# A change to a kernel

A Trainium2 kernel in raw Bass. Each change is traced through the code before it is run; then its result is given, and at the end why.

## The inputs

From the reference program:

~~~python
D_MODEL = 1024
BATCH = 1
SEQ = 2048
DEPTH = 1
DEC_BATCH = 8
DEC_SEQ = 1
PAST_LEN = 16384
PAGE_SIZE = 128
D_A = D_MODEL // 2
D_B = D_MODEL // 2
D_MIX = D_A + D_B
N_POOL = 4
POOL_WINDOWS = (2, 4, 8, 16)
POOL_GC = D_A // N_POOL
POOL_BUF = max(POOL_WINDOWS) - 1
HEAD_DIM = 128
N_HEADS_B = D_B // HEAD_DIM
D_QKV = 3 * D_B
CONV_K = 4
GDN_CHUNK = 64
D_IN = 2 * D_A + D_QKV + D_B + 2 * N_HEADS_B
EPS = 1e-6
kernel_name = 'hybrid_pool_gdn_decoder_step'
_drawn_inputs = setup_inputs
def setup_inputs(seed: int = 0) -> dict:
    key = jax.random.key(seed)
    ks = jax.random.split(key, 20)
    def nrm(k, shape, s):
        return jax.random.normal(k, shape, jnp.float32) * s
    dt = jnp.exp(jax.random.uniform(ks[16], (DEPTH, N_HEADS_B), jnp.float32, math.log(1e-3), math.log(1e-1)))
    return {
        'x_prompt': nrm(ks[0], (BATCH, SEQ, D_MODEL), 1.0),
        'x_sample': nrm(ks[1], (DEC_BATCH, DEC_SEQ, D_MODEL), 1.0),
        'c_prompt': nrm(ks[2], (BATCH, D_MODEL), 1.0),
        'c_sample': nrm(ks[3], (DEC_BATCH, D_MODEL), 1.0),
        'state_pool': nrm(ks[4], (DEPTH, DEC_BATCH, POOL_BUF, D_A), 1.0),
        'state_conv': nrm(ks[5], (DEPTH, DEC_BATCH, CONV_K - 1, D_QKV), 1.0),
        'state_ssm': nrm(ks[6], (DEPTH, DEC_BATCH, N_HEADS_B, HEAD_DIM, HEAD_DIM), 0.05),
        'w_ada': nrm(ks[7], (DEPTH, D_MODEL, 3 * D_MODEL), 0.1 * D_MODEL ** -0.5),
        'b_ada': nrm(ks[8], (DEPTH, 3 * D_MODEL), 0.01),
        'pre_norm_w': 1.0 + nrm(ks[9], (DEPTH, D_MODEL), 0.05),
        'post_norm_w': 1.0 + nrm(ks[10], (DEPTH, D_MODEL), 0.05),
        'w_in': nrm(ks[11], (DEPTH, D_MODEL, D_IN), D_MODEL ** -0.5),
        'conv_w': nrm(ks[12], (DEPTH, CONV_K, D_QKV), CONV_K ** -0.5),
        'pool_w': nrm(ks[13], (DEPTH, N_POOL, POOL_GC, POOL_GC), POOL_GC ** -0.5),
        'pool_scale': 1.0 + nrm(ks[14], (DEPTH, D_A), 0.05),
        'a_log': jnp.log(jax.random.uniform(ks[15], (DEPTH, N_HEADS_B), jnp.float32, 1.0, 16.0)),
        'dt_bias': dt + jnp.log(-jnp.expm1(-dt)),
        'o_norm_w': 1.0 + nrm(ks[17], (DEPTH, HEAD_DIM), 0.05),
        'w_out': nrm(ks[18], (DEPTH, D_MIX, D_MODEL), D_MIX ** -0.5),
    }
def setup_inputs(seed=0):
    import zlib
    import numpy as np
    out = dict(_drawn_inputs(seed))
    spreads = {}
    factors = {'post_norm_w': 8.0, 'pool_scale': 8.0, 'o_norm_w': 8.0}
    for name, (base, spread) in spreads.items():
        noise = np.random.default_rng([zlib.crc32(name.encode()), seed]).standard_normal(out[name].shape)
        drawn = base * np.exp(spread * noise) if base else spread * noise
        out[name] = __import__('jax').numpy.asarray(drawn.astype(out[name].dtype))
    for name, factor in factors.items():
        out[name] = (out[name] * factor).astype(out[name].dtype)
    return out
~~~

## The kernel

This version passes the check below. Parts that the changes do not touch are left out, as marked.

~~~python
from contextlib import ExitStack
import concourse.bass as bass
from concourse import mybir
F32 = mybir.dt.float32
F32R = mybir.dt.float32r
BF16 = mybir.dt.bfloat16
ALU = mybir.AluOpType
ACT = mybir.ActivationFunctionType
AX = mybir.AxisListType
P = 128
DM = 1024
KT = DM // P
SEQ = 2048
BT = 512
NB = SEQ // BT
C = 128
NC = BT // C
H = 4
NQ = 12
NG = 4
# ... lines 21 to 24 left out
ZB, ZA, UA, OUT = 12, 16, 20, 24
EPS = 1e-6
LEVELS = (2, 4, 8, 16, 32, 64)
NL = len(LEVELS)
# ... lines 29 to 34 stand in the diff
        self.sem, self.per, self.step = sem, per, step
        self.credit = per if credit is None else credit
# ... lines 37 to 45 left out
def slot_plan():
    out, n = [], 0
    for k in range(SLOTS):
# ... lines 49 to 51 left out
        out.append((r if r < NC else None, p, r - 1 if r > 0 and q is not None else None, q,
                    list(range(n, upto))))
# ... lines 54 to 59 stand in the diff
SAMPLE_SLOT = {"conv": 2, "square": 4, "root": 5, "delta": 9, "rows": 11, "mean": 12, "gate": 38, "pool": 54,
# ... lines 61 to 76 stand in the diff
        if t == 6:
            jobs.append(("sg", 0))
    jobs.append(("sb", 0))
    for slot, (c, p, sc, q, thirds) in enumerate(PLAN):
# ... lines 81 to 85 left out
        if c is not None:
# ... lines 87 to 92 left out
            elif p % 2:
                jobs.append(("w", c * NL + (p - 3) // 2))
            else:
                lv = (p - 4) // 2
                if lv < NL - 1:
# ... lines 98 to 109 stand in the diff
        jobs.append(("sop", m))
    jobs += [("yt", 7), ("sgt", 0), ("sgt", 1), ("syt", 0), ("syt", 1)]
    return jobs
JOBS = psum_jobs()
JOB_AT = {job: n for n, job in enumerate(JOBS)}
def sample_plan_steps():
# ... lines 116 to 120 left out
    for slot, (c, p, sc, q, thirds) in enumerate(PLAN):
        out += [f"pj{12 + n // 3}" for n in thirds if n < 36 and n % 3 == 0]
        for name, at in SAMPLE_SLOT.items():
            if at == slot:
                out += steps.get(name, [])
    return out
def sample_out_steps():
    out = []
    for m in range(9):
        out += [f"pj{OUT + m}"] if m < 8 else []
        out += ["krow"] if m == 0 else []
        out += [f"se{m - 1}", f"sn{m - 1}"] if m else []
        out += ["gr0", "gr1"] if m == 8 else []
    return out
SAMPLE_STEPS = {
    "pe": ["hs"] + [f"{kind}{n}" for kind, n in JOBS if kind in SAMPLE_JOBS],
# ... lines 137 to 141 left out
def layer_kernel(nc, a):
    ctx = ExitStack()
    with ctx:
# ... lines 145 to 151 left out
        def event(name, per, step=1, credit=None):
            return Event(ctx.enter_context(nc.semaphore(name)), per, step, credit)
        def chain(name, per, *steps):
            shared = ctx.enter_context(nc.semaphore(name))
            return [Event(shared, per, at=i, turns=len(steps)) for i in range(len(steps))]
        def sem(name):
            return ctx.enter_context(nc.semaphore(name))
        KB = 1024
        ra = region("region_a", 32 * KB)
        cq = over("cq", ra, 0, [P, NQ, BT])
        mtb = over("mtb", ra, 24 * KB, [P, 2, H, C])
        yv = over("yv", ra, 28 * KB, [P, 2, H, C])
        yhi = over("yhi", ra, 0, [P, KT, BT], F32R)
        ylo = over("ylo", ra, 16 * KB, [P, KT, BT], F32R)
# ... lines 166 to 168 left out
        ub = over("ub", rb, 8 * KB, [P, H, C])
        ve = over("ve", rb, 10 * KB, [P, H, C])
        ao = over("ao", rb, 12 * KB, [P, H, C])
# ... lines 172 to 174 left out
        y32 = over("y32", rc, 0, [P, KT, BT])
# ... lines 176 to 239 left out
        oss = sb("oss", [P, H]); on0 = sb("on0", [P, H]); on = sb("on", [P, H])
# ... lines 241 to 246 left out
        pj = over("pj", rf, 3072, [P, 24, NS])
# ... lines 248 to 263 left out
        def bank(kind, n=0):
            return ring[JOB_AT[kind, n] % BANKS]
        def heads(t):
            return t[:, :].rearrange("p (h c) -> p h c", h=H)
        def bc(col, n=C):
            return col.unsqueeze(2).to_broadcast([P, H, n])
# ... lines 270 to 293 left out
        sk_0, sk_f, odb_0, ry_0, ry_f, ftab_f = chain(
            "pool_factors", 1, "sk_0", "sk_f", "odb_0", "ry_0", "ry_f", "ftab_f")
        tanh_f, z_f = event("tanh_f", 8), event("z_f", 8)
        u_f, u_in, u_out, u_add, win_f = (event("u_f", 4), event("u_in", 4), event("u_out", 4),
                                          event("u_add", 10), event("win_f", 4))
        pooled_f, ya_f = event("pooled_f", 4), event("ya_f", 4)
        kt_f, gb_in, d_e, x_0 = (event(n, NC) for n in ("kt_f", "gb_in", "d_e", "x_0"))
# ... lines 301 to 312 stand in the diff
        per_job = {"gates": 1, "gt": 1, "gc": 1, "ss": 8, "pool": 4, "w": NC * NL, "xx": NC * (NL - 1), "yy": NC * NL,
                   "yt": 8, "xf": 8}
        job = {kind: event("job_" + kind, per_job.get(kind, NC)) for kind in dict.fromkeys(k for k, _ in JOBS)}
        reader = {"gates": [g_c], "gt": [g_y, g_t], "gc": [gc_f], "ss": [ss_ev], "pool": [ya_f], "kt": [kt_f], "vt": [rv_f],
# ... lines 317 to 329 left out
        def done(who, step):
            return sample_sem[who], SAMPLE_STEPS[who].index(step) + 1
# ... lines 332 to 341 left out
        def bank_free(eng, it, kind, n=0, *needs):
# ... lines 343 to 464 left out
        def _(act):
# ... lines 466 to 486 left out
            def tile(it, t):
                act.wait_ge(*proj(it, t))
                if t < NQ:
                    act.wait_ge(*conv(it, t - 2))
                    act.wait_ge(*hist_out(it, t - 2))
                    nc.scalar.activation(raw[:, t % 2, CK - 1:], acc[t % 2][:], ACT.Copy).then_inc(raw_f.sem, 1)
                elif t < UA:
                    z = t - ZB
                    if z == 0:
                        act.wait_ge(*job["ss"](it, 7))
                        act.wait_ge(*job["ss"](it, 6))
                    act.wait_ge(*z_f(it, z - 2))
                    nc.scalar.activation(tmpa[:, t % 2], acc[t % 2][:], ACT.Tanh, scale=0.5).then_inc(tanh_f.sem, 1)
                elif t < OUT:
                    g = t - UA
                    act.wait_ge(*pooled_f(it, g - 2))
                    act.wait_ge(*u_out(it, g - 2))
                    nc.scalar.activation(ubuf[:, g % 2, PB:], acc[t % 2][:], ACT.Copy).then_inc(u_f.sem, 1)
                else:
# ... lines 506 to 511 stand in the diff
                    act.wait_ge(*proj(it, -1))
# ... lines 513 to 521 left out
            def block_of(it, last=False):
# ... lines 523 to 529 stand in the diff
                                             ACT.Tanh, scale=0.5).then_inc(g_t.sem, 1)
# ... lines 531 to 554 left out
                act.wait_ge(*yb_f(it, -1))
                nc.scalar.activation(eg[:], gcs[:], ACT.Exp).then_inc(g_eg.sem, 1)
# ... lines 557 to 564 stand in the diff
                    if c is not None and p == 0:
                        act.wait_ge(*job["kt"](it, c))
                        act.wait_ge(*job["su"](it, c - 2)) if c >= 2 else act.wait_ge(*yr_f(it, -1))
                        nc.scalar.activation(ktok[:, c % 2], heads(bank("kt", c)), ACT.Copy).then_inc(kt_f.sem, 1)
                        act.wait_ge(*d_2(it, c))
                        nc.scalar.activation(dcy[:], dcy[:], ACT.Exp).then_inc(d_e.sem, 1)
                    elif c is not None and p == 2:
                        act.wait_ge(*job["xt"](it, c))
                        act.wait_ge(*job["w"](it, c * NL - 1))
                        nc.scalar.activation(xv[:], heads(bank("xt", c)), ACT.Copy).then_inc(x_0.sem, 1)
                    if q == 1 and sc is not None:
                        act.wait_ge(*job["u"](it, sc))
                        act.wait_ge(*ve_f(it, sc - 1))
                        act.wait_ge(*job["mv"](it, sc - 1)) if sc else act.wait_ge(*yr_f(it, -1))
# ... lines 579 to 585 stand in the diff
                                act.wait_ge(*xsq(it, -1))
# ... lines 587 to 608 stand in the diff
                        front_h(act, it, m)
                if not last:
                    split_hi(it, NW)
                for t in range(4):
                    act.wait_ge(*ytok_f(it, 7))
                    act.wait_ge(*ry_0(it, -1))
# ... lines 615 to 628 left out
        def front_lo(dve, it, m):
            dve.wait_ge(*h_hi(it, m))
            nc.vector.tensor_tensor(hlo[:, m], htmp[:, m % 2], hhi[:, m].bitcast(F32), ALU.subtract).then_inc(h_lo.sem, 1)
# ... lines 632 to 638 stand in the diff
            nc.vector.memset(ones[:], 1.0)
# ... lines 640 to 650 left out
            nc.vector.tensor_tensor(mod[:, 0:16], spare[0][:, 0:144].rearrange("p (m s) -> p m s", m=16),
                                    bada[:, 0:16].unsqueeze(2).to_broadcast([P, 16, 1 + NS]), ALU.add).then_inc(s_pre, 1)
# ... lines 653 to 675 left out
            for m in range(2):
                cols = slice(m * BT, (m + 1) * BT)
# ... lines 678 to 687 left out
            def convolve(it, t):
# ... lines 689 to 692 left out
                nc.vector.tensor_scalar(cacc[:, t % 2], r[:, 0:BT], cw[:, t, 0:1], None, ALU.mult).then_inc(conv_a.sem, 1)
# ... lines 694 to 698 left out
            def stat(it, t):
                dve.wait_ge(*job["ss"](it, t))
                if t == 0:
# ... lines 702 to 707 stand in the diff
                dve.wait_ge(*tanh_f(it, z))
                if z == 0:
                    dve.wait_ge(*y_out(it, -1))
                nc.vector.scalar_tensor_tensor(out=yk, in0=tmpa[:, t % 2], scalar=1.0, in1=acc[t % 2][:],
                                               op0=ALU.add, op1=ALU.mult).then_inc(z_f.sem, 1)
            def sample_tile(it, t):
                dve.wait_ge(*done("pe", f"sp{t}"))
                if t == 0:
                    dve.wait_ge(*h_lo(it, -1))
                if t >= OUT:
                    nc.vector.tensor_copy(hs[:, t - OUT], bank("sp", t)[:, 0:NS]).then_inc(*step("dve", f"pj{t}"))
                else:
                    nc.vector.tensor_copy(pj[:, t], bank("sp", t)[:, 0:NS]).then_inc(*step("dve", f"pj{t}"))
            def sample_slot(it, slot):
# ... lines 722 to 786 left out
                    nc.vector.tensor_tensor(dl[:, 1], dl[:, 1], rk[:, 1], ALU.mult).then_inc(*s("on"))
# ... lines 788 to 790 left out
                if slot == SAMPLE_SLOT["pool"]:
                    for g in range(NG):
                        w = 2 << g
                        nc.vector.tensor_reduce(pls[:, g], pbuf[:, PB - (w - 1):PB, g].rearrange("p j s -> p s j"), AX.X,
                                                ALU.add).then_inc(*s(f"pl{g}"))
                    after("pl3")
                    nc.vector.tensor_tensor(pls[:], pls[:], pj[:, 20:24], ALU.add).then_inc(*s("pl4"))
                    after("pl4")
                    for g in range(NG):
                        nc.vector.scalar_tensor_tensor(out=pls[:, g], in0=pls[:, g], scalar=1.0 / (2 << g), in1=pj[:, 20 + g],
                                                       op0=ALU.mult, op1=ALU.subtract).then_inc(*s(f"pl{5 + g}"))
# ... lines 802 to 807 left out
                                                       op1=ALU.mult).then_inc(*s("yma" if g == 3 else f"ym{g}"))
            def sample_out(it, m):
                def s(name):
                    return step("dve", name)
                if m < 8:
                    if m == 0:
                        dve.wait_ge(*done("pe", "sp23"))
                    sample_tile(it, OUT + m)
                if m == 0:
                    dve.wait_ge(*proj(it, OUT - 1))
                    dve.wait_ge(*done("dve", "drow"))
                    nc.vector.tensor_tensor(krow[:], drow[:, 0].unsqueeze(1).to_broadcast([32, 32, P]),
                                            ident[0:32, 0:32].unsqueeze(2).to_broadcast([32, 32, P]), ALU.mult).then_inc(*s("krow"))
                if m >= 1:
# ... lines 822 to 826 left out
                    nc.vector.tensor_tensor(ssm[:, r], ssm[:, r], heads(bank("sop", r)), ALU.add).then_inc(*s(f"sn{r}"))
                if m == 8:
                    dve.wait_ge(sm_x, 32)
                    for e in range(2):
                        dve.wait_ge(*done("pe", f"sgt{e}"))
                        nc.vector.tensor_tensor(gr8[:, e * 512:(e + 1) * 512], bank("sgt", e)[0:NS, :],
# ... lines 833 to 843 stand in the diff
                        nc.vector.tensor_tensor(ga[:], bank("gt")[:, 0:32].rearrange("p (c e) -> p c e", c=NC)[:, :, 4:8],
                                                vec[:, DTB:DTB + 4].unsqueeze(1).to_broadcast([P, NC, H]), ALU.add
                                                ).then_inc(g_y.sem, 1)
                        dve.wait_ge(*g_t(it, 0))
# ... lines 848 to 854 stand in the diff
                                                       op1=ALU.add).then_inc(g_sp.sem, 1)
                        dve.wait_ge(*g_sp(it, 0))
                        dve.wait_ge(*job["gc"](it, -1))
# ... lines 858 to 864 stand in the diff
# ... lines 865 to 867 left out
                        nc.vector.tensor_tensor(gd[:], gcs[:, 1], gcs[:, 0], ALU.subtract).then_inc(g_d.sem, 1)
# ... lines 869 to 895 left out
                nc.vector.tensor_scalar(kk1[:], ssb[:, 0:4].rearrange("p h c -> p c h"), EPS, None, ALU.add).then_inc(k_1.sem, 1)
# ... lines 897 to 901 left out
# ... lines 902 to 907 stand in the diff
                            zmul(it, t)
                        if last and n % 3 == 0 and t < OUT:
                            sample_tile(it, t)
                        if n % 3 == 2 and UA <= t - 1 < OUT:
# ... lines 912 to 914 left out
                            nc.vector.scalar_tensor_tensor(out=pooled[:, g % 2], in0=win[:, g % 2, PB:],
                                                           scalar=1.0 / (2 << g), in1=ubuf[:, g % 2, PB:],
                                                           op0=ALU.mult, op1=ALU.subtract).then_inc(pooled_f.sem, 1)
# ... lines 918 to 982 left out
                    if sc is not None and q == 0:
# ... lines 984 to 988 left out
                        nc.vector.tensor_tensor(tks[:], heads(bank("ks", sc)), bc(eg[:, 0, sc]), ALU.mult).then_inc(ks_t.sem, 1)
                        dve.wait_ge(*ks_t(it, sc))
                        dve.wait_ge(*rv_f(it, sc))
                        nc.vector.tensor_tensor(rv[:, sc % 2], rv[:, sc % 2], tks[:], ALU.subtract).then_inc(r_f.sem, 1)
                        dve.wait_ge(*job["qs"](it, sc))
                        dve.wait_ge(*job["ot"](it, sc - 1))
                        nc.vector.tensor_tensor(ao[:], heads(bank("qs", sc)), bc(eg[:, 0, sc]), ALU.mult).then_inc(ao_f.sem, 1)
                    if sc is not None and q == 1:
                        dve.wait_ge(*u_c(it, sc))
                        dve.wait_ge(*job["su"](it, sc - 1))
                        dve.wait_ge(*bke_f(it, 0))
                        if sc == 0:
# ... lines 1001 to 1012 stand in the diff
                        yo = y32[:, 4:8, sc * C:(sc + 1) * C]
                        nc.vector.scalar_tensor_tensor(out=yo, in0=heads(bank("ot", sc)), scalar=vec[:, ONW:ONW + 1], in1=yo,
# ... lines 1015 to 1033 stand in the diff
                    else:
# ... lines 1035 to 1038 left out
                nc.vector.tensor_copy(ytok[:, :, 7 * P:8 * P], heads(bank("yt", 7))).then_inc(ytok_f.sem, 1)
                dve.wait_ge(*ry_f(it, 0))
                dve.wait_ge(*ytok_f(it, 7))
# ... lines 1042 to 1063 left out
        def held(pool):
            pool.nop().then_inc(pool_held, 1)
        def front_rx(pool, it):
# ... lines 1067 to 1070 left out
            nc.gpsimd.tensor_scalar(rx0[:], ssx[:], 1.0 / DM, EPS, ALU.mult, ALU.add).then_inc(rx_0.sem, 1)
            pool.wait_ge(*rx_0(it, 0))
            nc.gpsimd.tensor_tensor(rx[:], rx0[:], mhalf[:, 0:4], ALU.pow).then_inc(rx_f.sem, 1)
        def front_hi(pool, it, m):
            pool.wait_ge(*h_f(it, m))
            held(pool)
            nc.gpsimd.tensor_copy(hhi[:, m], htmp[:, m % 2]).then_inc(h_hi.sem, 1)
# ... lines 1078 to 1084 stand in the diff
            nc.gpsimd.memset(mhalf[:], -0.5).then_inc(s_modc, 1)
# ... lines 1086 to 1088 left out
            nc.gpsimd.tensor_scalar(s8[:, 1:2], s8[:, 0:1], 1.0 / DM, EPS, ALU.mult, ALU.add).then_inc(*step("pool", "rx0"))
            pool.wait_ge(*done("pool", "rx0"))
            nc.gpsimd.tensor_tensor(s8[:, 2:3], s8[:, 1:2], mhalf[0:NS, 0:1], ALU.pow).then_inc(*step("pool", "rx"))
            for m in range(8):
                front_hi(pool, PROLOGUE, m)
            for t in range(2):
                pool.wait_ge(*w_hi(0, t))
                nc.gpsimd.tensor_tensor(wlo[:, t], wraw[:, t], whi[:, t].bitcast(F32), ALU.subtract).then_inc(w_lo.sem, 1)
# ... lines 1097 to 1132 left out
            def block_of(it, last=False):
                for t in range(NQ):
# ... lines 1135 to 1143 left out
                    nc.gpsimd.tensor_copy(hist[:, t], raw[:, t % 2, BT:BT + CK - 1]).then_inc(hist_out.sem, 1)
                pool.wait_ge(*ss_ev(it, 7))
                pool.wait_ge(*sk_f(it, -1))
                held(pool)
                nc.gpsimd.tensor_scalar(sk0[:], ssb[:, 0:4].rearrange("p h c -> p c h"), EPS, None, ALU.add).then_inc(sk_0.sem, 1)
# ... lines 1149 to 1165 stand in the diff
                    if sc is not None and q == 0:
# ... lines 1167 to 1185 stand in the diff
                        pool.wait_ge(*done("dve", "sst1"))
                        pool.wait_ge(*done("pool", "half"))
                        nc.gpsimd.tensor_tensor(rk[:, 1].rearrange("p h s -> p (h s)"), sst[:, 0:4].rearrange("p h s -> p (h s)"),
                                                spw[:], ALU.pow).then_inc(*step("pool", "rk"))
                    if last and slot == SAMPLE_SLOT["mean"]:
                        pool.wait_ge(*done("dve", "ms2"))
                        nc.gpsimd.tensor_tensor(rk[:, 1].rearrange("p h s -> p (h s)"), rk[:, 0].rearrange("p h s -> p (h s)"),
                                                spw[:], ALU.pow).then_inc(*step("pool", "rstd"))
# ... lines 1194 to 1200 stand in the diff
                    if not last:
# ... lines 1202 to 1205 left out
                pool.wait_ge(*ry_f(it, -1))
                held(pool)
                nc.gpsimd.tensor_scalar(ry0[:], ssy[:], 1.0 / DM, EPS, ALU.mult, ALU.add).then_inc(ry_0.sem, 1)
                pool.wait_ge(*ry_0(it, 0))
                pool.wait_ge(*yn_f(it, -1))
                nc.gpsimd.tensor_tensor(ry[:], ry0[:], mhalf[:, 0:4], ALU.pow).then_inc(ry_f.sem, 1)
# ... lines 1212 to 1227 left out
                last = nc.tensor.transpose(bank("xf", m)[:, t * P:(t + 1) * P], xb[:, t, m * P:(m + 1) * P], ident[:])
            last.then_inc(job["xf"].sem, 1)
        @block.tensor
        def _(pe):
# ... lines 1232 to 1273 left out
                                 stop=True).then_inc(s_row, 1)
# ... lines 1275 to 1289 stand in the diff
                if ks[-1] == KT - 1:
                    last.then_inc(proj.sem, 1)
            def four(it, kind, i, left, right, *needs, n=C):
                bank_free(pe, it, kind, i, *needs)
                for h in range(H):
                    last = nc.tensor.matmul(bank(kind, i)[:, h * n:(h + 1) * n], left(h), right(h), start=True, stop=True)
                last.then_inc(job[kind].sem, 1)
            def turn(it, kind, n, what, *needs):
# ... lines 1298 to 1300 left out
                last.then_inc(job[kind].sem, 1)
            def sample_tile(it, t):
                rhs = hs if t < OUT else ym
                pe.wait_ge(*w_lo(it, t))
                if t == 0:
                    pe.wait_ge(*done("dve", "h"))
                if t == OUT:
                    pe.wait_ge(*done("dve", "yma"))
                    pe.wait_ge(*done("dve", "ymb"))
                bank_free(pe, it, "sp", t)
                for k in range(KT):
                    last = nc.tensor.matmul(bank("sp", t)[:, 0:NS], wraw[:, t % 2, k], rhs[:, k], start=(k == 0), stop=(k == KT - 1))
                last.then_inc(*step("pe", f"sp{t}"))
# ... lines 1314 to 1350 left out
            def sample_rows(it, kind, what):
                for m in range(8):
# ... lines 1353 to 1355 left out
                    if m % 4 == 3:
                        last.then_inc(*step("pe", f"{kind}{m // 4}"))
            def block_of(it, last=False):
                for t in range(NQ):
# ... lines 1360 to 1366 stand in the diff
                            nc.tensor.matmul(bank("gates")[0:8, :], wgh[:, k], hlo[:, k], start=False, stop=False)
# ... lines 1368 to 1380 stand in the diff
                        nc.tensor.matmul(bank("gc")[:, 16:32], ones[:], g16, start=True, stop=True).then_inc(job["gc"].sem, 1)
# ... lines 1382 to 1392 left out
                if last:
                    bank_free(pe, it, "sb")
                    pe.wait_ge(*done("dve", "g_d1"))
# ... lines 1396 to 1401 stand in the diff
                        if n < 36:
# ... lines 1403 to 1434 left out
                    if sc is not None:
                        s = slice(sc * C, (sc + 1) * C)
                        if q == 0:
                            four(it, "ks", sc, lambda h: cq[:, h, s], lambda h: st[:, h], (s_f, sc - 1))
                            four(it, "qs", sc, lambda h: cq[:, 4 + h, s], lambda h: st[:, h])
                        elif q == 1:
# ... lines 1441 to 1456 stand in the diff
                        front_pe(pe, it, m)
# ... lines 1458 to 1538 left out
~~~

## The check

Each version is built for the chip and then run in the instruction-level simulator with its race detector on. The run must end, and the outputs must be finite and agree with the reference within bounds. A version can fail by a data race, a semaphore race, a deadlock, NaN or inf, wrong values, a read of memory that it has not written, or a refusal by the build. The simulator fills memory that was never written with NaN and refuses most reads of bytes that still belong to an earlier tile.

## Change 1, to the kernel above

~~~diff
--- before.py
+++ after.py
@@ -29,6 +29,7 @@
 NPREP = 3 + 2 * NL
 SLOTS = (NC + 1) * NPREP
 THIRDS = 42
+GATES = 3
 BANKS = 6
 class Event:
     def __init__(self, sem, per, step=1, credit=None, at=0, turns=1):
@@ -54,6 +55,13 @@
         n = upto
     return out
 PLAN = slot_plan()
+def norm_step(slot):
+    for n in (1, 2):
+        if slot >= n and PLAN[slot - n][2] is not None and PLAN[slot - n][3] == 2:
+            return PLAN[slot - n][2], n
+    return None, 0
+def split_step(slot):
+    return PLAN[slot - 2][2] if slot >= 2 and PLAN[slot - 2][3] == 3 and PLAN[slot - 2][2] != NC - 1 else None
 def pool_after(n):
     g, rest = divmod(n - 3 * (UA - 12) - 8, 3)
     return g if rest == 0 and 0 <= g < NG else None
@@ -61,16 +69,16 @@
                "pooled": 56, "mixed": 57}
 SAMPLE_JOBS = ("sp", "sg", "sb", "s2", "kv", "dt", "son", "spl", "sgt", "sop", "syt")
 def absent(kind, last):
-    return kind == "xf" if last else kind in SAMPLE_JOBS
+    return kind == "none" or (kind == "xf" if last else kind in SAMPLE_JOBS)
 def psum_jobs():
     jobs = []
     for t in range(NQ):
         jobs.append(("sp", t))
-        if t == 1:
+        if t == GATES:
             jobs.append(("gates", 0))
-        if t == 2:
+        if t == GATES + 1:
             jobs.append(("gt", 0))
-        if t == 5:
+        if t == GATES + 4:
             jobs.append(("gc", 0))
         if t >= 2 and t - 2 < 8:
             jobs.append(("ss", t - 2))
@@ -98,12 +106,14 @@
                     jobs.append(("xx", c * (NL - 1) + lv))
                 jobs.append(("yy", c * NL + lv))
         if sc is not None:
-            jobs += {0: [("ks", sc), ("qs", sc)], 1: [("u", sc)], 2: [("su", sc), ("mv", sc)],
+            jobs += {0: [("ks", sc), ("qs", sc)], 1: [("u", sc)], 2: [("mv", sc), ("su", sc)],
                      3: [("ot", sc)]}[q]
+            if sc == NC - 1 and q == 2:
+                jobs += [("sp", OUT), ("sp", OUT + 1)]
         jobs += {"square": [("s2", 0), ("kv", 0)], "rows": [("dt", 0), ("son", 0)], "pooled": [("spl", 0)]}.get(
             next((n for n, at in SAMPLE_SLOT.items() if at == slot), None), [])
     for m in range(8):
-        jobs.append(("sp", OUT + m))
+        jobs.append(("sp", OUT + m) if m >= 2 else ("none", m))
         if m >= 1:
             jobs.append(("yt", m - 1))
         jobs.append(("xf", m))
@@ -301,12 +311,13 @@
         rv_f, d_1, d_2, d_b, lt_f, mt_f, y_0, y_1 = chain(
             "dve_prep", NC, "rv_f", "d_1", "d_2", "d_b", "lt_f", "mt_f", "y_0", "y_1")
         w_f, y_l, x_l = event("w_f", NC * NL), event("y_l", NC * NL), event("x_l", NC * (NL - 1))
-        ks_t, r_f, ao_f, ve_f, s_f, o_f, yb_f = chain(
-            "dve_scan", NC, "ks_t", "r_f", "ao_f", "ve_f", "s_f", "o_f", "yb_f")
-        o_n0, o_n, o_sq, o_s = chain("pool_norm", NC, "o_n0", "o_n", "o_sq", "o_s")
+        ks_t, r_f, ao_f, ve_f, o_f, s_f, o_n, o_s, yb_f = chain(
+            "dve_scan", NC, "ks_t", "r_f", "ao_f", "ve_f", "o_f", "s_f", "o_n", "o_s", "yb_f")
+        o_rt = event("o_rt", NC)
         sdec_f, u_c = event("sdec_f", NC), event("u_c", NC)
         o_sq4 = event("o_sq4", 4 * NC)
-        yhi_f, ylo_f, ytt_f, ytok_f = (event(n, 8) for n in ("yhi_f", "ylo_f", "ytt_f", "ytok_f"))
+        yhi_f, ytt_f, ytok_f = (event(n, 8) for n in ("yhi_f", "ytt_f", "ytok_f"))
+        ylo_f = event("ylo_f", 6)
         ysq, yn_f, yr_f = event("ysq", 4), event("yn_f", 4), event("yr_f", 4)
         xsq, rx_0, rx_f, xn = event("xsq", 4), event("rx_0", 1), event("rx_f", 1), event("xn", 4)
         h_f, h_hi, h_lo = event("h_f", 8), event("h_hi", 8), event("h_lo", 8)
@@ -506,6 +517,8 @@
                     m = t - OUT
                     act.wait_ge(*job["yt"](it, m - 2))
                     nc.scalar.activation(ytt[:, m % 2], acc[t % 2][:], ACT.Copy).then_inc(ytt_f.sem, 1)
+            def split_cols(cols):
+                nc.scalar.activation(yhi[:, 4:8, cols], y32[:, 4:8, cols], ACT.Copy).then_inc(yhi_f.sem, 1)
             def silu_sq(it, t):
                 act.wait_ge(*conv(it, t))
                 if t == 0:
@@ -523,7 +536,7 @@
                 for t in range(NQ):
                     if t:
                         split_hi(it, t)
-                    if t == 2:
+                    if t == GATES + 1:
                         act.wait_ge(*job["gt"](it, 0))
                         act.wait_ge(*g_b(it, -1))
                         nc.scalar.activation(btt[:], bank("gt")[:, 0:32].rearrange("p (c e) -> p c e", c=NC)[:, :, 0:4],
@@ -557,8 +570,9 @@
                 act.wait_ge(*g_d(it, 0))
                 nc.scalar.activation(ekg[:], gd[:], ACT.Exp).then_inc(g_ekg.sem, 1)
                 for slot, (c, p, sc, q, thirds) in enumerate(PLAN):
+                    norm, step_ = norm_step(slot)
                     for n in thirds:
-                        if n < 36 and n % 3 == 0:
+                        if n < 39 and n % 3 == 0:
                             split_hi(it, 12 + n // 3)
                         if n < 36 and n % 3 == 2:
                             tile(it, 12 + n // 3)
@@ -579,7 +593,7 @@
                         nc.scalar.activation(ub[:], heads(bank("u", sc)), ACT.Copy).then_inc(u_c.sem, 1)
                     if q == 2 and sc is not None:
                         act.wait_ge(*o_f(it, sc))
-                        act.wait_ge(*o_n0(it, sc - 1))
+                        act.wait_ge(*o_n(it, sc - 1))
                         for h in range(H):
                             act.wait_ge(*o_sq4(it, 4 * sc + h - 1))
                             if h == 0 and sc == 0:
@@ -587,22 +601,28 @@
                                 act.wait_ge(*ysq(it, -1))
                             nc.scalar.activation(junk[:, 0:C], ao[:, h], ACT.Square,
                                                  accum_out=oss[:, h:h + 1]).then_inc(o_sq4.sem, 1)
+                    if split_step(slot) is not None:
+                        ch = split_step(slot)
+                        act.wait_ge(*yb_f(it, ch))
+                        split_cols(slice(ch * C, (ch + 1) * C))
+                    if sc == NC - 1 and q == 0:
+                        for m in range(4):
+                            act.wait_ge(*job["ks"](it, NC - 1))
+                            act.wait_ge(*ya_f(it, NG - 1))
+                            nc.scalar.activation(yhi[:, m], y32[:, m], ACT.Copy).then_inc(yhi_f.sem, 1)
                     if last and slot == SAMPLE_SLOT["conv"]:
                         act.wait_ge(*done("dve", "cv6"))
                         nc.scalar.activation(cs[:], ct[:], ACT.Silu).then_inc(*step("act", "silu"))
                     if last and slot == SAMPLE_SLOT["gate"]:
                         act.wait_ge(*done("dve", "pj19"))
                         nc.scalar.activation(zs[:], pj[:, 12:20], ACT.Tanh, scale=0.5).then_inc(*step("act", "z_tanh"))
-                for m in range(8):
-                    act.wait_ge(*yb_f(it, NC - 1))
-                    act.wait_ge(*job["ot"](it, NC - 1))
-                    act.wait_ge(*ya_f(it, NG - 1))
-                    nc.scalar.activation(yhi[:, m], y32[:, m], ACT.Copy).then_inc(yhi_f.sem, 1)
+                act.wait_ge(*yb_f(it, NC - 1))
+                split_cols(slice(BT - C, BT))
                 act.wait_ge(*o_sq4(it, 4 * NC - 1))
                 if not last:
                     front_act(act, it)
                 for m in range(8):
-                    if not (last and m == 7):
+                    if m and not (last and m == 7):
                         split_hi(it, OUT + m)
                     tile(it, OUT + m)
                     if not last:
@@ -632,7 +652,7 @@
         @block.vector
         def _(dve):
             for ev in (conv_a, conv, ss_ev, g_c, g_y, g_sp, g_g, g_b, gc_f, g_d, k_1, k_2, b_f, bke_f, z_f, pooled_f, ya_f,
-                       rv_f, d_1, d_2, d_b, lt_f, mt_f, y_0, y_1, y_l, x_l, w_f, ks_t, r_f, ao_f, ve_f, s_f, o_f, yb_f,
+                       rv_f, d_1, d_2, d_b, lt_f, mt_f, y_0, y_1, y_l, x_l, w_f, ks_t, r_f, ao_f, ve_f, s_f, o_f, o_n, o_s, yb_f,
                        ylo_f, ytok_f, yn_f, yr_f):
                 dve.nop().then_inc(ev.sem, ev.per)
             nc.vector.memset(st[:], 0.0)
@@ -702,6 +722,12 @@
                     dve.wait_ge(*k_1(it, -1))
                     dve.wait_ge(*odb_0(it, -1))
                 nc.vector.tensor_copy(ssb[:, t], bank("ss", t)[:, 0:NC]).then_inc(ss_ev.sem, 1)
+            def split_y(it, m):
+                dve.wait_ge(*yhi_f(it, NC - 1 + m))
+                nc.vector.tensor_tensor(ylo[:, m], y32[:, m], yhi[:, m].bitcast(F32), ALU.subtract).then_inc(ylo_f.sem, 1)
+            def split_cols(cols):
+                nc.vector.tensor_tensor(ylo[:, 4:8, cols], y32[:, 4:8, cols], yhi[:, 4:8, cols].bitcast(F32), ALU.subtract
+                                        ).then_inc(ylo_f.sem, 1)
             def zmul(it, t):
                 z = t - ZB
                 yk = y32[:, (z + 4) % 8]
@@ -833,11 +859,11 @@
                                                 pw8[:, e * 512:(e + 1) * 512], ALU.mult).then_inc(*s(f"gr{e}"))
             def block_of(it, last=False):
                 for t in range(NQ):
-                    if t == 1:
+                    if t == GATES:
                         dve.wait_ge(*job["gates"](it, 0))
                         dve.wait_ge(*job["gt"](it, -1))
                         nc.vector.tensor_copy(gsb[:], bank("gates")[0:8, :]).then_inc(g_c.sem, 1)
-                    if t == 2:
+                    if t == GATES + 1:
                         dve.wait_ge(*job["gt"](it, 0))
                         dve.wait_ge(*g_t(it, 0))
                         dve.wait_ge(*g_sp(it, -1))
@@ -848,7 +874,7 @@
                         dve.wait_ge(*b_f(it, -1))
                         nc.vector.tensor_scalar(beta[:], btt[:], 0.5, 0.5, ALU.mult, ALU.add).then_inc(g_b.sem, 1)
                     convolve(it, t)
-                    if t == 2:
+                    if t == GATES + 1:
                         dve.wait_ge(*g_l(it, 0))
                         dve.wait_ge(*g_y(it, 0))
                         nc.vector.scalar_tensor_tensor(out=gsp[:], in0=ga[:], scalar=0.0, in1=gl1[:], op0=ALU.max,
@@ -858,7 +884,7 @@
                         dve.wait_ge(*gb_in(it, -1))
                         nc.vector.tensor_tensor(gg[:], gsp[:], vec[:, NEA:NEA + 4].unsqueeze(1).to_broadcast([P, NC, H]),
                                                 ALU.mult).then_inc(g_g.sem, 1)
-                    if t == 5:
+                    if t == GATES + 4:
                         dve.wait_ge(*job["gc"](it, 0))
                         dve.wait_ge(*g_eg(it, -1))
                         dve.wait_ge(*d_1(it, -1))
@@ -902,6 +928,7 @@
                 dve.wait_ge(*g_ekg(it, 0))
                 nc.vector.tensor_tensor(bke[:], bb[:], ekg[:], ALU.mult).then_inc(bke_f.sem, 1)
                 for slot, (c, p, sc, q, thirds) in enumerate(PLAN):
+                    norm, step_ = norm_step(slot)
                     for n in thirds:
                         t = 12 + n // 3
                         if n % 3 == 2 and t < UA:
@@ -1001,12 +1028,32 @@
                             dve.wait_ge(*yr_f(it, -1))
                         nc.vector.tensor_tensor(ve[:], ub[:], bc(bke[:, sc]), ALU.mult).then_inc(ve_f.sem, 1)
                     if sc is not None and q == 2:
+                        if sc == NC - 1:
+                            for m in range(2):
+                                split_y(it, m)
+                        dve.wait_ge(*job["mv"](it, sc))
+                        dve.wait_ge(*ao_f(it, sc))
+                        nc.vector.tensor_tensor(ao[:], ao[:], heads(bank("mv", sc)), ALU.add).then_inc(o_f.sem, 1)
                         dve.wait_ge(*job["su"](it, sc))
                         dve.wait_ge(*sdec_f(it, sc))
                         nc.vector.tensor_tensor(st[:], sdec[:], heads(bank("su", sc)), ALU.add).then_inc(s_f.sem, 1)
-                        dve.wait_ge(*job["mv"](it, sc))
-                        dve.wait_ge(*ao_f(it, sc))
-                        nc.vector.tensor_tensor(ao[:], ao[:], heads(bank("mv", sc)), ALU.add).then_inc(o_f.sem, 1)
+                        if sc == NC - 1:
+                            for m in range(2, 4):
+                                split_y(it, m)
+                    if norm is not None and step_ == 1:
+                        dve.wait_ge(*o_sq4(it, 4 * norm + 3))
+                        dve.wait_ge(*odb_0(it, 0))
+                        dve.wait_ge(*o_rt(it, norm - 1))
+                        nc.vector.scalar_tensor_tensor(out=on0[:], in0=oss[:], scalar=1.0 / P, in1=odb[:, norm], op0=ALU.mult,
+                                                       op1=ALU.add).then_inc(o_n.sem, 1)
+                        if norm == NC - 1:
+                            dve.wait_ge(*yhi_f(it, NC - 2))
+                            dve.wait_ge(*job["mv"](it, NC - 1))
+                            split_cols(slice(0, BT - C))
+                    if norm is not None and step_ == 2:
+                        dve.wait_ge(*o_rt(it, norm))
+                        dve.wait_ge(*o_f(it, norm))
+                        nc.vector.tensor_tensor(ao[:], ao[:], bc(on[:]), ALU.mult).then_inc(o_s.sem, 1)
                     if sc is not None and q == 3:
                         dve.wait_ge(*job["ot"](it, sc))
                         dve.wait_ge(*z_f(it, 3))
@@ -1015,19 +1062,14 @@
                                                        op0=ALU.mult, op1=ALU.mult).then_inc(yb_f.sem, 1)
                     if last:
                         sample_slot(it, slot)
-                for m in range(8):
-                    dve.wait_ge(*yhi_f(it, m))
-                    if m == 0:
-                        dve.wait_ge(*job["mv"](it, NC - 1))
-                        dve.wait_ge(*ya_f(it, NG - 1))
-                        dve.wait_ge(*yb_f(it, NC - 1))
-                    nc.vector.tensor_tensor(ylo[:, m], y32[:, m], yhi[:, m].bitcast(F32), ALU.subtract).then_inc(ylo_f.sem, 1)
+                dve.wait_ge(*yhi_f(it, 7))
+                split_cols(slice(BT - C, BT))
                 if not last:
                     front_xn(dve, it)
                 for m in range(8):
                     if m >= 1:
                         dve.wait_ge(*job["yt"](it, m - 1))
-                        dve.wait_ge(*ylo_f(it, 7))
+                        dve.wait_ge(*ylo_f(it, 5))
                         nc.vector.tensor_copy(ytok[:, :, (m - 1) * P:m * P], heads(bank("yt", m - 1))).then_inc(ytok_f.sem, 1)
                     if last:
                         sample_out(it, m)
@@ -1078,7 +1120,7 @@
         @block.gpsimd
         def _(pool):
             for ev in (w_lo, hist_in, hist_out, sk_0, sk_f, odb_0, u_in, u_out, u_add, win_f, ftab_f, gb_in,
-                       sdec_f, o_n0, o_n, o_sq, o_s, ry_0, ry_f):
+                       sdec_f, o_rt, ry_0, ry_f):
                 pool.nop().then_inc(ev.sem, ev.per)
             pool.dma_start(poolw[:], a["pool_w"]).then_inc(y_out.sem, 16)
             nc.gpsimd.memset(half[:], 0.5)
@@ -1149,17 +1191,18 @@
                 pool.wait_ge(*sk_0(it, 0))
                 pool.wait_ge(*rv_f(it, -1))
                 nc.gpsimd.tensor_tensor(sk[:].rearrange("p c h -> p (c h)"), sk0[:].rearrange("p c h -> p (c h)"), half[:], ALU.pow).then_inc(sk_f.sem, 1)
-                pool.wait_ge(*o_n0(it, -1))
+                pool.wait_ge(*o_n(it, -1))
                 held(pool)
                 nc.gpsimd.tensor_scalar(odb[:], ssb[:, 4:8].rearrange("p h c -> p c h"), EPS, EPS * P, ALU.add, ALU.mult).then_inc(odb_0.sem, 1)
                 for slot, (c, p, sc, q, thirds) in enumerate(PLAN):
+                    norm, step_ = norm_step(slot)
                     if c is not None and p == 0:
                         pool.wait_ge(*job["gb"](it, c - 1))
                         pool.wait_ge(*g_g(it, 0))
                         held(pool)
                         nc.gpsimd.tensor_copy(gb4[:], bc(gg[:, c])).then_inc(gb_in.sem, 1)
                     for n in thirds:
-                        if n < 36 and n % 3 == 0:
+                        if n < 39 and n % 3 == 0:
                             split_lo(it, 12 + n // 3)
                         if n % 3 == 2 and UA <= 12 + n // 3 < OUT:
                             u_tile(it, 12 + n // 3)
@@ -1167,19 +1210,9 @@
                         pool.wait_ge(*g_eg(it, 0))
                         pool.wait_ge(*s_f(it, sc - 1))
                         nc.gpsimd.tensor_tensor(sdec[:], st[:], bc(eg[:, 1, sc]), ALU.mult).then_inc(sdec_f.sem, 1)
-                    if sc is not None and q == 2:
-                        pool.wait_ge(*o_sq4(it, 4 * sc + 3))
-                        pool.wait_ge(*o_n(it, sc - 1))
-                        pool.wait_ge(*odb_0(it, 0))
-                        held(pool)
-                        nc.gpsimd.tensor_scalar(on0[:], oss[:], 1.0 / P, None, ALU.mult).then_inc(o_n0.sem, 1)
-                        pool.wait_ge(*o_n0(it, sc))
-                        nc.gpsimd.tensor_tensor(on0[:], on0[:], odb[:, sc], ALU.add).then_inc(o_n.sem, 1)
-                        pool.wait_ge(*o_n(it, sc))
-                        pool.wait_ge(*o_s(it, sc - 1))
-                        nc.gpsimd.tensor_tensor(on[:], on0[:], mhalf[:, 0:H], ALU.pow).then_inc(o_sq.sem, 1)
-                        pool.wait_ge(*o_sq(it, sc))
-                        nc.gpsimd.tensor_tensor(ao[:], ao[:], bc(on[:]), ALU.mult).then_inc(o_s.sem, 1)
+                    if norm is not None and step_ == 1:
+                        pool.wait_ge(*o_n(it, norm))
+                        nc.gpsimd.tensor_tensor(on[:], on0[:], mhalf[:, 0:H], ALU.pow).then_inc(o_rt.sem, 1)
                     if last and slot == SAMPLE_SLOT["root"]:
                         pool.wait_ge(*silu(it, NQ - 1))
                         nc.gpsimd.memset(spw[:], -0.5).then_inc(*step("pool", "half"))
@@ -1194,7 +1227,7 @@
                 if not last:
                     front_rx(pool, it)
                 for m in range(8):
-                    if not (last and m == 7):
+                    if m and not (last and m == 7):
                         split_lo(it, OUT + m)
                     if m == 0 and not last:
                         pool.wait_ge(*proj(it, OUT - 1))
@@ -1275,15 +1308,15 @@
             pe.wait_ge(s_rowc, 2)
             def tile(it, t, third=None):
                 hi, lo = (hhi, hlo) if t < OUT else (yhi, ylo)
-                ks = range(KT) if third is None else (range(0, 3), range(3, 6), range(6, 8))[third]
+                ks = range(KT) if third is None else (range(0, 3), range(3, 6), range(6, 8), range(0, 4), range(4, 8))[third]
                 for k in ks:
                     if k == 0:
                         pe.wait_ge(*w_lo(it, t))
                         tile_reader(pe, it, t)
-                        if t == OUT:
-                            pe.wait_ge(*ylo_f(it, 7))
                     if t == 0:
                         pe.wait_ge(*h_lo(it, k - 8))
+                    if t == OUT:
+                        pe.wait_ge(*ylo_f(it, k if k < 4 else 5))
                     nc.tensor.matmul(acc[t % 2][:], whi[:, t % 2, k], hi[:, k], start=(k == 0), stop=False)
                     nc.tensor.matmul(acc[t % 2][:], whi[:, t % 2, k], lo[:, k], start=False, stop=False)
                     last = nc.tensor.matmul(acc[t % 2][:], wlo[:, t % 2, k], hi[:, k], start=False, stop=(k == KT - 1))
@@ -1360,7 +1393,7 @@
                     if last:
                         sample_tile(it, t)
                     tile(it, t)
-                    if t == 1:
+                    if t == GATES:
                         bank_free(pe, it, "gates")
                         for k in range(KT):
                             nc.tensor.matmul(bank("gates")[0:8, :], wgh[:, k], hhi[:, k], start=(k == 0), stop=False)
@@ -1368,13 +1401,13 @@
                             mm = nc.tensor.matmul(bank("gates")[0:8, :], wgl[:, k], hhi[:, k], start=False,
                                                     stop=(k == KT - 1))
                         mm.then_inc(job["gates"].sem, 1)
-                    if t == 2:
+                    if t == GATES + 1:
                         bank_free(pe, it, "gt", 0, (g_c, 0))
                         pe.nop().then_inc(pe_held, 1)
                         for c in range(NC):
                             mm = nc.tensor.transpose(bank("gt")[:, c * 8:(c + 1) * 8], gsb[:, c * C:(c + 1) * C], ident[0:8, 0:8])
                         mm.then_inc(job["gt"].sem, 1)
-                    if t == 5:
+                    if t == GATES + 4:
                         bank_free(pe, it, "gc", 0, (g_g, 0))
                         g16 = gg[:].rearrange("p c h -> p (c h)")
                         nc.tensor.matmul(bank("gc")[:, 0:16], upper[:], g16, start=True, stop=True)
@@ -1396,6 +1429,7 @@
                     nc.tensor.matmul(bank("sb")[:, 0:64], ones[0:NS, :], gdg[:].rearrange("p s e -> p (s e)"), start=True,
                                      stop=True).then_inc(*step("pe", "sb0"))
                 for slot, (c, p, sc, q, thirds) in enumerate(PLAN):
+                    norm, step_ = norm_step(slot)
                     for n in thirds:
                         if last and n < 36 and n % 3 == 0:
                             sample_tile(it, 12 + n // 3)
@@ -1441,16 +1475,21 @@
                             four(it, "u", sc, lambda h: yv[:, sc % 2, h], lambda h: rv[:, sc % 2, h],
                                  (r_f, sc), (y_l, sc * NL + NL - 1))
                         elif q == 2:
+                            four(it, "mv", sc, lambda h: mtb[:, sc % 2, h], lambda h: ub[:, h], (u_c, sc), (mt_f, sc))
                             four(it, "su", sc, lambda h: ktok[:, sc % 2, h], lambda h: ve[:, h], (ve_f, sc), (kt_f, sc))
-                            four(it, "mv", sc, lambda h: mtb[:, sc % 2, h], lambda h: ub[:, h], (u_c, sc), (mt_f, sc))
+                            if sc == NC - 1:
+                                for m in range(2):
+                                    if last:
+                                        sample_tile(it, OUT + m)
+                                    tile(it, OUT + m, 3)
                         else:
                             turn(it, "ot", sc, lambda h: ao[:, h], (o_s, sc))
                     if last:
                         sample_slot(it, slot)
                 for m in range(8):
-                    if last:
+                    if last and m >= 2:
                         sample_tile(it, OUT + m)
-                    tile(it, OUT + m)
+                    tile(it, OUT + m, 4 if m < 2 else None)
                     if m >= 1:
                         turn(it, "yt", m - 1, lambda t: ytt[:, (m - 1) % 2, t * P:(t + 1) * P], (ytt_f, m - 1))
                     if not last:
~~~

### Trace

1. The hunks, in order.
 - `GATES = 3`, with `norm_step` and `split_step` derived from PLAN.
 - `absent` knows "none". gates/gt/gc jobs move from t 1/2/5 to 3/4/7. mv is placed before su. sp 24 and 25 move to the slot with sc 3, q 2. Two "none" jobs enter the tail.
 - Events: the `pool_norm` chain goes, `dve_scan` gains o_n and o_s, `o_rt` is new, `ylo_f` has per 6.
 - ACT: yhi[4:8] is split by columns and yhi[0:4] in slot (3, q 0); split_hi(24) moves to n = 36.
 - DVE: split_y, split_cols, the norm in two steps, `ao` finished before `st`.
 - Pool: only the pow remains, writing `on`; split_lo moves likewise.
 - PE: tiles 24 and 25 run k 0..3 in slot (3, q 2) and k 4..7 in the tail.

2. Does tile 25 on PE wait for weights that are split only in the tail? The Pool prologue splits tiles 0 and 1 (`for t in range(2): pool.wait_ge(*w_hi(0, t))`). The loop then calls split_hi with 1..11, 12..23 and 24..31, plus NW, and the last block skips 31 and NW. The argument x must therefore prepare tile x+1: the last block calls up to 30 and needs tile 31. So split_hi(24), now at n = 36, prepares tile 25. Tile 25 reuses the buffer of tile 23, whose last third is n = 35. Tile 26 is prepared by split_hi(25) at tail m = 1, after ACT has taken tile 24. No cycle appears.

3. Accumulation. `range(0, 4)` opens acc[0] for tile 24 and acc[1] for tile 25, each with start at k = 0. `range(4, 8)` continues with start False and stops at k = 7, where `ks[-1] == KT - 1` increments proj. Order is 24 then 25. The printed slots put ring banks, not acc, between the halves. The PSUM rule that one group must not clear another's bits is not touched by any printed line.

4. ylo_f counts. DVE issues split_y 0 and 1 (indices 0, 1), split_y 2 and 3 (2, 3), columns 0..383 (4) and columns 384..511 (5): six. PE waits `ylo_f(it, k if k < 4 else 5)` at t == OUT. Tile 25 follows tile 24 on PE, so those waits cover it. The ytok wait at index 5 agrees.

5. yhi_f counts. Chunks 0, 1, 2 give 0..2, m 0..3 give 3..6, the last chunk gives 7: eight. split_y(m) waits 3+m. Could chunk 2's split be issued after the m splits, so that indices shift? Then split_y(3), waiting index 6, would still need all seven, while split_y(0) on index 3 would need four increments, which are m 0 and 1 plus chunks 0 and 1. Each m would still be covered, and the later column split follows split_y(3) on DVE.

6. Aliasing in region_a. yhi[m] sits on cq[m] at 2m KiB, ylo[0:4] at 16..24 KiB on cq[8:12], ylo[4:6] on mtb, ylo[6:8] on yv.
 - yhi[4:8] for chunk ch overwrites those columns of cq[4:8], read by qs(ch). yb_f(ch) follows ot(ch), which PE issues after qs(ch); matmuls complete in program order, as the Trainium skill's TensorE page states. Other chunks use other columns.
 - yhi[0:4] overwrites cq[0:4] after ks(3), the last printed reader.
 - ylo[0:4] follows that through yhi_f, and the value transposes for chunk 3 are earlier PE work.
 - ylo[4:8] columns 0..383 overwrite mtb and yv. The DVE line `dve.wait_ge(*job["mv"](it, NC - 1))` closes both, since u(3) precedes mv(3) on PE.

7. Norm chain. The `dve_scan` order is ks_t, r_f, ao_f, ve_f, o_f, s_f, o_n, o_s, yb_f. DVE issues q 0: three, q 1: ve_f, q 2: o_f then s_f, slot+1: o_n, slot+2: o_s, q 3: yb_f. This holds if the q 3 slot is at least two after q 2; step 2 stands before the q 3 code, so exactly two also works. The q positions are in left-out lines 49 to 51. With 15 slots per chunk and four stages, nothing printed contradicts it.

8. Hazards in the norm.
 - oss: DVE waits o_sq4(4*norm+3); ACT's next write waits o_n(sc-1).
 - on0: its rewrite waits o_rt(norm-1), after Pool read it.
 - on: Pool writes after o_n(norm), whose shared-chain value includes o_s(norm-1), the previous reader.
 - ao: the multiply waits o_rt and o_f, and the squares were awaited in step 1.
 - odb: the next block's write waits o_n(it, -1).
 - Priming: o_n and o_s are in the DVE list, o_rt in the Pool list. `bc(on[:])` with SBUF operands is a legal DVE multiply, the same shape as the old Pool one. The printed ALU.pow stays on Pool.

9. Can ACT block at slot (3, q 0) on ya_f(3)? pool_after gives g = 3 at n = 24+8+9 = 41, the last third. The pooled sample work is at slots 54 to 57 and pj23 at n = 33 must precede slot 54, so the thirds run well ahead of 75 slots. Group 3 needs ACT for tile 23 at n = 35, already issued. DVE reaches ya before split_y unless n = 41 fell past q 1; the distribution is left out and printed slots suggest otherwise.

10. Ring. Call sp24 position j: sp25 j+1, ot(3) j+2, none0 j+3, xf0 j+4, none1 j+5, yt0 j+6 on the bank of sp24. In the last block yt0 needs pj24. DVE copies it at tail m = 0, before it waits for yt(0) at m = 1. sp26 at j+8 takes ot(3)'s bank. No cycle. sp24's wait on yma and ymb is met by slot 57. PE issue order mv, su, sp24, sp25 matches JOBS. How bank_free treats "none" is in left-out code, but `absent` returns True for it in every block.

11. mv before su: DVE now waits mv, increments o_f, then su, and both engines have the same order. Pool's sdec for the next chunk still waits s_f.

12. Gates at 3/4/7: PE's gt after tile 4 needs g_c from DVE at t = 3, and tile 4's weights come from split_hi(3). ACT waits gt at its t = 4, after taking tile 3. hhi and hlo live until tile 23. DVE, ACT, PE and JOBS all shift by two; gc lands at 7 after sg at 6, as both lists place it.

13. Weighing: no printed line gives a fault. The riskiest new access is ylo[4:8] over mtb and yv while the scan's last chunk is finishing, closed by the wait on mv(3). What remains uncertain is the hidden slot spacing and the hidden ring search. The forecast is that the version passes.

Verdict before the run: it passes the check (chance of passing: 73 in 100).

### Result

The version deadlocked.

~~~text
DeadlockException: Deadlock detected!
simulate(): machine quiescent with 9 timeline(s) still parked — deadlock:
  Core 0: PE waits for DVE, DVE waits for PE.
  The program has branches, so an instruction said to be still to come may never run.
  Core 0: PE is stuck at I-8693 (EventSemaphore, just before kernel.py:1333): sample_dve (Sem218) is 78 and must be >= 79. DVE I-3585 (TensorCopy, kernel.py:744) would add 1, but comes 2 instructions after I-3582, where DVE is stuck; 28 more instructions would add to it.
  Core 0: DVE is stuck at I-3582 (EventSemaphore, just before kernel.py:1073): job_yt (Sem186) is 32 and must be >= 33. PE I-8697 (Matmult, kernel.py:1333) would add 1, but comes 4 instructions after I-8693, where PE is stuck; 7 more instructions would add to it.
  Core 0: SP is stuck at I-382 (DMACopy, kernel.py:429): sample_pe (Sem215) is 35 and must be >= 37. PE I-8703 (Matmult, kernel.py:1381) would add 1, but comes 9 instructions after I-8693, where PE is stuck; 16 more instructions would add to it.
  Core 0: PL is stuck at I-4588 (TensorTensor, kernel.py:1141): w_hi (Sem105) is 156 and must be >= 157. ACT I-1584 (Activation, kernel.py:497) would add 1, but comes 3 instructions after I-1580, where ACT is stuck; 3 more instructions would add to it.
  Core 0: ACT is stuck at I-1580 (EventSemaphore, just before kernel.py:519): proj (Sem
~~~

## Trying a fix

The message has DVE short of job_yt 33, while PE, due to issue that turn's four transposes, needs sample_dve 79. In `psum_jobs` every tail round ends with `("sop", m)`, which step 10 does not count. With sp24 at j: sp25 j+1, ot j+2, none0 j+3, xf0 j+4, sop0 j+5, none1 j+6, yt0 j+7. With six banks yt0 takes sp25's bank, so its `bank_free` likely waits for pj25. DVE copies pj25 in `sample_out` at m = 1, after waiting for yt0: a cycle, set off by placing `("sp", OUT + 1)` before the tail. A repair must free that bank before DVE waits for yt0. Copying pj24 and pj25 both at m = 0 does so and leaves every bank in place; the step list must follow.

~~~diff
--- before.py
+++ after.py
@@ -138,5 +138,5 @@
     out = []
     for m in range(9):
-        out += [f"pj{OUT + m}"] if m < 8 else []
+        out += [f"pj{OUT + n}" for n in {0: (0, 1), 1: ()}.get(m, (m,)) if m < 8]
         out += ["krow"] if m == 0 else []
         out += [f"se{m - 1}", f"sn{m - 1}"] if m else []
@@ -839,5 +839,6 @@
                     if m == 0:
                         dve.wait_ge(*done("pe", "sp23"))
-                    sample_tile(it, OUT + m)
+                    for n in {0: (0, 1), 1: ()}.get(m, (m,)):
+                        sample_tile(it, OUT + n)
                 if m == 0:
                     dve.wait_ge(*proj(it, OUT - 1))
~~~

PE issues sp25 before the tail, so the copy at m = 0 can proceed and yt0's bank is free before DVE waits for yt0. The wait on sp23 still precedes both writes to `hs`. The step order becomes pj24, pj25, krow, as issued. Later, yt1 waits for sn0 and yt2 for sn1, each earlier on DVE, so no second cycle appears. The risk is a left-out line that depends on the old order, or a late fault of the last block; a pass is likely. Chance of passing: 88 in 100.

The patched version passed the check.

The run confirms that the deadlock is gone and that the last block finishes; it was not run on a chip. The two hunks were tested together. The body of `bank_free` is left out, but the message shows the wait itself: PE stands just before the transposes of `turn` and needs the count that the next copy into `hs`, pj25, would give. The patch cures the order itself. It gives up no part of the change; in program order krow now stands behind pj25's copy. It is not the only possible repair, as "must free that bank before DVE waits for yt0" suggests: an order of jobs that gives yt0 another bank would break the same cycle. That was not run.

## Why change 1 failed

The kernel's own ring rule, `ring[JOB_AT[kind, n] % BANKS]`, decides: the reader of a bank's previous tenant must not stand behind a wait on the next tenant. Before the change, sp25 stood directly before yt0 in the same tail trip, so the two never shared a bank. The same in-order waits would hang a chip (not run); the Trainium skill's page on debugging hangs lists unsatisfiable semaphore waits as a cause.

The trace in hindsight. The forecast was wrong. Step 10 failed: "none1 j+5, yt0 j+6 on the bank of sp24". It left out `jobs.append(("sop", m))`, printed right after the xf line's hunk. The step then checked pj24, which DVE does copy at m = 0, and never asked when pj25 is copied. The unchanged `sample_out` and `sample_out_steps` show it.

Its "sp26 at j+8 takes ot(3)'s bank" is false too: sp26 is at j+10, on the bank of xf0. "No cycle" and step 13's "no printed line gives a fault" fall with it.

To carry over. When jobs in a PSUM ring are added, removed or moved, recount positions with every append in the loop, unchanged ones included. For each new sharer of a bank, check that the previous tenant's reader does not stand behind a wait on the new job, either in its own engine's program or through a wait on another engine. A job that is absent in a block is not a tenant there.
